# A change to a kernel

A Trainium2 kernel in raw Bass. Each change is traced through the code before it is run; then its result is given, and at the end why.

## The inputs

From the reference program:

~~~python
D_MODEL = 1024
BATCH = 1
SEQ = 256
DEPTH = 2
ATT_HEADS = 4
D_ATT = D_MODEL // 2
ATT_DV = D_ATT // ATT_HEADS
ATT_DK = ATT_DV // 2
CC_CH = D_MODEL // 4
CC_GROUPS = 4
CC_K = 31
SC_CH = D_MODEL // 4
SC_K = 3
D_MIX = D_ATT + CC_CH + SC_CH
Q_COLS = ATT_HEADS * 2 * ATT_DK
K_COLS = ATT_HEADS * 2 * ATT_DK
V_COLS = ATT_HEADS * ATT_DV
CC_COLS = 2 * CC_CH
SC_COLS = 3 * SC_CH
D_IN = Q_COLS + K_COLS + V_COLS + CC_COLS + SC_COLS
D_FF = ((8 * D_MODEL // 3 + 255) // 256) * 256
MEM_LEN = 256
XA_HEADS = 4
XA_HD = D_MODEL // XA_HEADS
Q_BLOCK = 128
EPS = 1e-6
kernel_name = "hymba_style_diffattn_conformer_shortconv_hybrid"
_drawn_inputs = setup_inputs
def setup_inputs(seed: int = 0) -> dict:
    key = jax.random.key(seed)
    ks = iter(jax.random.split(key, 40))
    def nrm(shape, scale):
        return jax.random.normal(next(ks), shape, jnp.float32) * scale
    def gain(shape):
        return 1.0 + nrm(shape, 0.02)
    L, D, F = DEPTH, D_MODEL, D_FF
    return {
        "x": nrm((BATCH, SEQ, D), 1.0),
        "mem": nrm((BATCH, MEM_LEN, D), 1.0),
        "ffn1_norm": gain((L, D)),
        "ffn1_w_gate": nrm((L, D, F), D ** -0.5),
        "ffn1_w_up": nrm((L, D, F), D ** -0.5),
        "ffn1_w_down": nrm((L, F, D), F ** -0.5),
        "mix_norm": gain((L, D)),
        "w_in": nrm((L, D, D_IN), D ** -0.5),
        "lam_q1": nrm((L, ATT_DK), 0.1),
        "lam_k1": nrm((L, ATT_DK), 0.1),
        "lam_q2": nrm((L, ATT_DK), 0.1),
        "lam_k2": nrm((L, ATT_DK), 0.1),
        "diff_subln": gain((L, ATT_DV)),
        "cc_dw": nrm((L, CC_K, CC_CH), CC_K ** -0.5),
        "cc_dw_b": nrm((L, CC_CH), 0.01),
        "cc_ln_g": gain((L, CC_CH)),
        "cc_ln_b": nrm((L, CC_CH), 0.01),
        "sc_dw": nrm((L, SC_K, SC_CH), SC_K ** -0.5),
        "w_out": nrm((L, D_MIX, D), D_MIX ** -0.5),
        "xa_norm": gain((L, D)),
        "mem_norm": gain((L, D)),
        "xa_wq": nrm((L, D, XA_HEADS * XA_HD), D ** -0.5),
        "xa_wkv": nrm((L, D, 2 * XA_HEADS * XA_HD), D ** -0.5),
        "xa_wo": nrm((L, XA_HEADS * XA_HD, D), D ** -0.5),
        "ffn2_norm": gain((L, D)),
        "ffn2_w_gate": nrm((L, D, F), D ** -0.5),
        "ffn2_w_up": nrm((L, D, F), D ** -0.5),
        "ffn2_w_down": nrm((L, F, D), F ** -0.5),
        "final_norm": gain((D,)),
    }
def setup_inputs(seed=0):
    import zlib
    import numpy as np
    out = dict(_drawn_inputs(seed))
    spreads = {}
    factors = {'ffn1_norm': 3.739,
     'lam_q1': 3.103,
     'lam_k2': 2.801,
     'diff_subln': 4.854,
     'cc_dw_b': 7.347,
     'cc_ln_g': 6.607,
     'cc_ln_b': 8.0,
     'xa_norm': 8.0,
     'mem_norm': 8.0,
     'ffn2_norm': 6.05,
     'final_norm': 2.745}
    for name, (base, spread) in spreads.items():
        noise = np.random.default_rng([zlib.crc32(name.encode()), seed]).standard_normal(out[name].shape)
        drawn = base * np.exp(spread * noise) if base else spread * noise
        out[name] = __import__('jax').numpy.asarray(drawn.astype(out[name].dtype))
    for name, factor in factors.items():
        out[name] = (out[name] * factor).astype(out[name].dtype)
    return out
~~~

## The kernel

This version passes the check below. Parts that the changes do not touch are left out, as marked.

~~~python
from contextlib import ExitStack
import concourse.bass as bass
from concourse import mybir
F32 = mybir.dt.float32
F32R = mybir.dt.float32r
BF16 = mybir.dt.bfloat16
ALU = mybir.AluOpType
ACT = mybir.ActivationFunctionType
AX_X = mybir.AxisListType.X
P = 128
EPS = 1e-6
NORMS = ("ffn1_norm", "mix_norm", "xa_norm", "ffn2_norm", "mem_norm")
D, T, L, F = 1024, 256, 2, 2816
# ... lines 14 to 16 left out
KD = D // P
TT = T // P
N = 512
CF = P
STEPS = F // CF
LAST = STEPS - 1
# ... lines 23 to 25 left out
SLOTS_H = 4
OUT_ORDER = (3, 2, 0, 1)
AHEAD = 0
PIECES = ((0, 4),)
FFN_BLOCKS = 3 * STEPS
MIDDLE = 11 + 8 + 4 + 4 + 4
# ... lines 32 to 38 stand in the diff
        for ks in head_parts(4 * l + 3 * f):
            for c in range(2):
                yield (stage, ("gu", c) + ks), 256 * (ks[1] - ks[0])
        for c in range(2, STEPS):
            for ks in ((0, 4), (4, 8)) if (l, f, c) == (0, 0, 2) else ((0, 8),):
                yield (stage, ("gu", c) + ks), 256 * (ks[1] - ks[0])
            if c < STEPS - 2:
                yield (stage, ("down", c - 2)), D
# ... lines 47 to 50 left out
    for stage, n in (("in", NIN), ("kv", NKV), ("out", NOUT), ("q", NQ), ("o", NO)):
# ... lines 52 to 54 left out
RING_BLOCKS = [((l,) + name, width) for l in range(L) for name, width in layer_blocks(l)]
INDEX = {name: i for i, (name, width) in enumerate(RING_BLOCKS)}
def ring_places():
    place, before, at = [], [], 0
    for i, (_, w) in enumerate(RING_BLOCKS):
        at = 0 if at + w > RING else at
# ... lines 61 to 66 left out
A_PAIR = (1, 0, 2, 3)
A_CC, A_SC, A_ATT = 0, 2, 4
C_GAIN = 0
C_SUB = C_GAIN + 8 * len(NORMS)
# ... lines 71 to 78 left out
NPAR = C_REST + 1
K_ID = 0
# ... lines 81 to 84 left out
class Signals:
    def __init__(self, sem, events):
        self.sem, self.order, self.n, self.next = sem, {e: i for i, e in enumerate(events)}, len(events), 0
# ... lines 88 to 92 left out
    def at(self, layer, event):
        return layer * self.n + self.order[event] + 1
def hymba_kernel(nc, x_d, mem_d, memT_d, w_d, par_d, const_d, fin_d, out_d):
    ctx = ExitStack()
    with ctx:
        def sb(name, shape, dt=F32):
            return ctx.enter_context(nc.sbuf_tensor(name, shape, dt))
        def sem(name):
            return ctx.enter_context(nc.semaphore(name))
# ... lines 102 to 112 left out
        a_hi, a_lo = a[:, :, 0, :], a[:, :, 1, :]
        m_hi = sb("m_hi", [P, KD, T], F32R)
        m_lo = sb("m_lo", [P, KD, T], F32R)
        hT_hi = sb("hT_hi", [P, SLOTS_H, T], F32R)
        hT_lo = sb("hT_lo", [P, SLOTS_H, T], F32R)
        const = sb("const", [P, NCONST])
        ident = const[:, K_ID:K_ID + P]
# ... lines 120 to 126 stand in the diff
        eps = sb("eps", [P, 8])
        ssq = sb("ssq", [P, 2, TT])
        var = sb("var", [P, TT])
        rinv = sb("rinv", [P, TT])
        ssm = sb("ssm", [P, TT])
        rmem = sb("rmem", [P, TT])
        junk = sb("junk", [P, D], BF16)
# ... lines 134 to 139 left out
        gu = scratch[:, 2 * T:4 * T].rearrange("p (b t) -> p b t", b=2)
        sg = scratch[:, 4 * T:5 * T]
        hT = scratch[:, 5 * T:6 * T]
        diag = scratch[:, 6 * T:7 * T]
# ... lines 144 to 153 left out
        acc = sb("acc", [P, 2, T])
# ... lines 155 to 177 left out
        gsub = sb("gsub", [P, 1])
        fing = gbc[:, :, :].rearrange("p t n -> p (t n)")
        y = vx
# ... lines 181 to 187 stand in the diff
        s_const = sem("const_loaded")
        s_mem = sem("mem_loaded")
        s_fing = sem("final_gain_loaded")
        s_par = sem("params_loaded")
        s_mraw = sem("memT_loaded")
        s_out = sem("out_stored")
# ... lines 194 to 196 left out
        s_blk = sem("block_multiplied")
# ... lines 198 to 207 left out
        s_ahi = sem("a_hi_ready")
        s_alo = sem("a_lo_ready")
        s_ssq = sem("ssq_ready")
        s_rinv = sem("rinv_ready")
        s_diag = sem("diag_ready")
        s_bc = sem("rinv_in_psum")
        s_rbc = sem("rinv_broadcast")
# ... lines 215 to 221 left out
        s_piece = sem("last_piece_summed")
        s_end = sem("last_x_updated")
        s_sqr = sem("last_squares_ready")
        s_bias = sem("last_bias_ready")
# ... lines 226 to 228 left out
        s_fin = [sem(f"final_ready{i}") for i in range(4)]
# ... lines 230 to 242 left out
        att_dve = signals("att_dve", ["lam2", "max0", "lam"] + [
# ... lines 244 to 255 left out
        def heads(l, stage):
            return [i for i, ((bl, bs, n), _) in enumerate(RING_BLOCKS)
                    if (bl, bs) == (l, stage) and (n in (0, 1, 2, 3) if stage in ("in", "q") else n[0] == "gu" and n[1] < 2)]
        def after_ffn(l, f):
            return heads(l, "in") if f == 0 else heads(l + 1, "ffn1") if l + 1 < L else []
        def last_of(l, stage):
            n = {"ffn1": ("last",), "ffn2": ("last",), "out": NOUT - 1, "o": NO - 1}[stage]
# ... lines 263 to 269 stand in the diff
        def chunk(l, f, c):
            return 2 * STEPS * l + STEPS * f + c + 1
        def gain(norm, k):
            c = C_GAIN + 8 * NORMS.index(norm) + k
            return par[:, c:c + 1]
        def col(c):
# ... lines 276 to 286 stand in the diff
            return bank[:, :].rearrange("p (k t) -> p k t", k=2)
        XA_S = (DB[0], DB[1], G[2], G[3])
        XA_PT = (DB[2], DB[3], G[0], G[1])
# ... lines 290 to 292 left out
        def _(sp):
# ... lines 294 to 312 left out
            def load(i):
                if BEFORE[i]:
                    sp.wait_ge(s_lo, BEFORE[i])
# ... lines 316 to 340 stand in the diff
                if (stage, n) == ("ffn1", ("down", 4)):
                    sp.dma_start(m_raw[:, :, :], memT_d).then_inc(s_mraw, 16)
                if (l, stage, n) == (0, "ffn1", ("down", 5)):
                    sp.dma_start(vx[:, :, :], mem_d.rearrange("(t p) n -> p t n", p=P)).then_inc(s_mem, 16)
# ... lines 345 to 354 stand in the diff
            def rsqrt(out, mean_sq, v, n):
                nc.gpsimd.tensor_tensor(v, mean_sq, eps[:, 0:n], ALU.add)
                pool.drain()
                return nc.gpsimd.tensor_tensor(out, v, half[:, 0:n], ALU.pow)
            nc.gpsimd.memset(ident, 1.0)
            pool.drain()
            nc.gpsimd.affine_select(ident, ident, [[-1, P]], ALU.is_equal, 0.0, base=0, channel_multiplier=1
# ... lines 362 to 366 left out
            nc.gpsimd.memset(eps[:, :], EPS).then_inc(s_init, 1)
            pool.wait_ge(s_x[3], 16)
            pool.dma_start(const[:, K_DIST:], const_d[:, K_DIST:]).then_inc(s_const, 16)
            pool.drain()
            def norm(l, phase):
# ... lines 372 to 374 left out
                rsqrt(rinv[:, :], var[:, :], var[:, :], TT).then_inc(s_rinv, 1)
            for l in range(L):
# ... lines 377 to 383 left out
                for t in range(TT):
                    squares = (att_act, att_dve)[t]
                    pool.wait_ge(squares.sem, squares.at(l, f"sso{t}"))
# ... lines 387 to 393 left out
        def _(act):
            A = nc.scalar.activation
            def split_block(i):
                if BEFORE[i]:
                    act.wait_ge(s_blk, BEFORE[i])
                act.wait_ge(w_in[i % LOADS], 16 * (i // LOADS + 1))
                A(w_hi[:, part(i)], w_raw[:, part(i)], ACT.Copy).then_inc(s_hi, 1)
            def split(l, stage, n):
                split_block(INDEX[l, stage, n] if stage[:3] == "ffn" else INDEX[l, stage, 0] + n)
# ... lines 403 to 419 stand in the diff
                    last.then_inc(s_ssq, 1)
            def norm_start(q):
                squares(q, 0)
                a_hi_part(q, range(4))
                squares(q, 1)
                a_hi_part(q, range(4, 8))
            def first_norm():
                parts = head_parts(0)
# ... lines 428 to 442 stand in the diff
                act.wait_ge(s_blk, gu_end(l, f, c))
                A(tail[:, :, :], GG[:, 2 * (c % 2):2 * (c % 2) + 2, T:], ACT.Copy).then_inc(s_tail, 1)
            def silu(l, f, c):
                act.wait_ge(s_gu, chunk(l, f, c))
                A(sg[:, :], gu[:, 0, :], ACT.Silu).then_inc(s_silu, 1)
            def hidden_hi(l, f, c):
                act.wait_ge(s_h, chunk(l, f, c))
                A(hT_hi[:, c % SLOTS_H, :], hT[:, :], ACT.Copy).then_inc(s_hhi, 1)
            def broadcast(l, f):
                act.wait_ge(s_bc, 2 * l + f + 1)
                A(rinv_bc[:, :], DB[0][:, 0:T], ACT.Copy, scale=float(CC)).then_inc(s_rbc, 1)
            def memory_hi(l, k):
                act.wait_ge(s_mraw, 16 * l + 16)
                A(m_hi[:, k, :], m_raw[:, k, :], ACT.Copy, scale=gain("mem_norm", k)).then_inc(s_mhi, 1)
# ... lines 457 to 497 left out
            def mixer(l):
# ... lines 499 to 502 left out
                act.wait_ge(s_blk, INDEX[l, "in", 0] + 4)
# ... lines 504 to 510 left out
                if l == 0:
                    act.wait_ge(s_mbc, 1)
                    A(rmem_bc[:, :], DB[3][:, 0:T], ACT.Copy, scale=float(CC)).then_inc(s_mrbc, 1)
                split(l, "in", 7)
                act.wait_ge(s_blk, INDEX[l, "in", 0] + 6)
# ... lines 516 to 531 left out
                def qk_copy(w, name):
                    act.wait_ge(s_blk, INDEX[l, "in", 0] + 9 + 2 * w)
# ... lines 534 to 550 left out
                act.wait_ge(s_blk, INDEX[l, "in", 0] + 13)
# ... lines 552 to 554 left out
                act.wait_ge(att_dve.sem, att_dve.at(l, "lam2"))
                A(elam[:, :], lam2[:, :], ACT.Exp).then_inc(att_act.sem, att_act.one("elam"))
                act.wait_ge(s_rmem, 1)
                def exp(u):
                    W = P * (u // HEADS + 1)
                    act.wait_ge(att_dve.sem, att_dve.at(l, f"max{u}"))
# ... lines 561 to 564 left out
                def o_copy(t):
                    act.wait_ge(att_pe.sem, att_pe.at(l, f"pv{HEADS * t + HEADS - 1}"))
# ... lines 567 to 569 left out
                for u in units:
                    split(l, "kv", u + 2)
                    if u == 5:
                        act.wait_ge(conv_pe.sem, conv_pe.at(l, "var"))
                        A(std[:, :], DB[3][:, 0:T], ACT.Sqrt, bias=eps[:, 0:1]).then_inc(conv_act.sem, conv_act.one("std"))
                    if u + 1 < len(units):
                        exp(u + 1)
                    if u == 5:
                        act.wait_ge(conv_dve.sem, conv_dve.at(l, "sc"))
                        A(a_hi[:, A_SC:A_SC + 2, :], accs[:, :, :], ACT.Copy).then_inc(conv_act.sem, conv_act.one("schi"))
                    if u == 7:
# ... lines 581 to 584 left out
                        A(a_hi[:, A_CC:A_CC + 2, :], sq[:, :, :], ACT.Copy).then_inc(conv_act.sem, conv_act.one("cchi"))
                    if u % 2:
                        act.wait_ge(s_blk, INDEX[l, "kv", 0] + u + 1)
                        ch = u // 2
                        for b in range(2):
                            if ch < 2:
                                last = A(kx_hi[:, 4 * ch + 2 * b:4 * ch + 2 * b + 2, :], pair(kv_banks(ch)[b]), ACT.Copy)
                            else:
                                last = A(vx_hi[:, b, (ch - 2) * N:(ch - 1) * N], kv_banks(ch)[b][:, :], ACT.Copy,
                                         scale=rmem[:, b:b + 1])
# ... lines 595 to 611 left out
                def o_hi(t):
                    act.wait_ge(att_pe.sem, att_pe.at(l, f"oT{t}"))
                    A(a_hi[:, A_ATT:, tok(t)], G[2 + t][:, :].rearrange("p (h t) -> p h t", h=HEADS), ACT.Copy,
                      scale=gsub[:, 0:1]).then_inc(att_act.sem, att_act.one(f"oT{t}"))
# ... lines 616 to 623 left out
            def cross(l):
# ... lines 625 to 627 left out
                def hq_hi_part(h):
                    act.wait_ge(s_blk, INDEX[l, "q", 0] + (4 if h < 2 else 6))
                    A(hq_hi[:, 2 * h:2 * h + 2, :], pair(G[h]), ACT.Copy).then_inc(xa_act.sem, xa_act.one(f"hq{h}"))
# ... lines 631 to 640 left out
                def oT_hi(h):
                    act.wait_ge(xa_pe.sem, xa_pe.at(l, f"pv{h}"))
                    A(a_hi[:, 2 * h:2 * h + 2, :], pair(XA_O[h]), ACT.Copy).then_inc(xa_act.sem, xa_act.one(f"oT{h}"))
# ... lines 644 to 659 left out
                split(l, "o", 3)
                pT_hi(3)
                oT_hi(2)
# ... lines 663 to 669 stand in the diff
                act.wait_ge(s_gain, 16 * l + 16)
                ffn(l, 0)
                act.wait_ge(s_par, 16 * l + 16)
                mixer(l)
# ... lines 674 to 698 stand in the diff
            def split_block(i):
                dve.wait_ge(s_hi, i)
                V.tensor_tensor(w_lo[:, part(i)], w_raw[:, part(i)], w_hi[:, part(i)].bitcast(F32), ALU.subtract
                                ).then_inc(s_lo, 1)
            def split(l, stage, n):
                split_block(INDEX[l, stage, n] if stage[:3] == "ffn" else INDEX[l, stage, 0] + n)
# ... lines 705 to 711 stand in the diff
                    xs = x[:, t, n * N:(n + 1) * N]
                    V.scalar_tensor_tensor(xs, DB[2 * n + t][:, :], factor, xs, ALU.mult, ALU.add
                                           ).then_inc(s_xup, 1)
# ... lines 715 to 717 left out
            def second_half(q):
                dve.wait_ge(s_blk, last_of(q // 4, LAST_STAGES[q % 4]) + 1)
# ... lines 720 to 724 left out
            def first_norm():
# ... lines 726 to 729 left out
                                ).then_inc(s_lo, 1)
                dve.wait_ge(s_gain, 16)
                parts = head_parts(0)
# ... lines 733 to 744 stand in the diff
                hidden(0, 0, 0)
                hidden_lo(0, 0, 0)
            def rinv_diag(l, f):
                dve.wait_ge(s_rinv, 4 * l + 3 * f + 1)
                for t in range(TT):
                    last = V.tensor_scalar(diag[:, tok(t)], ident, rinv[:, t:t + 1], None, ALU.mult)
                last.then_inc(s_diag, 1)
            def pair_sum(l, f, c):
                dve.wait_ge(s_tail, chunk(l, f, c))
                V.tensor_tensor(gu[:, :, :], GG[:, 2 * (c % 2):2 * (c % 2) + 2, 0:T], tail[:, :, :], ALU.add
                                ).then_inc(s_sum, 1)
# ... lines 756 to 762 left out
            def hidden(l, f, c):
                dve.wait_ge(s_silu, chunk(l, f, c))
                V.tensor_tensor(hT[:, :], gu[:, 1, :], sg[:, :], ALU.mult).then_inc(s_h, 1)
# ... lines 766 to 769 left out
            def memory_lo(l, k):
                dve.wait_ge(s_mhi, KD * l + k + 1)
                V.scalar_tensor_tensor(m_lo[:, k, :], m_raw[:, k, :], gain("mem_norm", k),
                                       m_hi[:, k, :].bitcast(F32), ALU.mult, ALU.subtract).then_inc(s_mlo, 1)
# ... lines 774 to 809 left out
            def mixer(l):
# ... lines 811 to 817 left out
                last.then_inc(att_dve.sem, att_dve.one("lam2"))
# ... lines 819 to 858 left out
                dve.wait_ge(s_blk, INDEX[l, "in", 0] + 7)
# ... lines 860 to 874 left out
                def kv_lo(ch):
# ... lines 876 to 884 left out
                    last.then_inc(att_dve.sem, att_dve.one(f"kvlo{ch}"))
                def scores(u):
# ... lines 887 to 900 left out
                    V.tensor_scalar(nmx[:, u % 2, :], mx[:, :], -SCALE, None, ALU.mult
                                    ).then_inc(att_dve.sem, att_dve.one(f"max{u}"))
                def combine(u):
# ... lines 904 to 912 left out
                    V.scalar_tensor_tensor(prob[:, 0:W], e_sb[:, u % 2, 0, 0:W], rden[:, 0:1],
                                           e_sb[:, u % 2, 1, 0:W], ALU.mult, ALU.subtract
                                           ).then_inc(att_dve.sem, att_dve.one(f"a{u}"))
                def o_squares(t):
# ... lines 917 to 920 left out
                    last.then_inc(att_dve.sem, att_dve.one(f"sso{t}"))
                def o_norm(t):
# ... lines 923 to 925 left out
                    last.then_inc(att_dve.sem, att_dve.one(f"on{t}"))
# ... lines 927 to 929 left out
                V.scalar_tensor_tensor(lam[:, :], elam[:, 0:1], col(C_INIT), elam[:, 1:2], ALU.add, ALU.subtract
                                       ).then_inc(att_dve.sem, att_dve.one("lam"))
                for u in units:
# ... lines 933 to 937 left out
                    if u == 1:
                        last.then_inc(conv_dve.sem, conv_dve.one("acc"))
# ... lines 940 to 966 left out
                def o_lo(t):
                    dve.wait_ge(att_act.sem, att_act.at(l, f"oT{t}"))
                    V.scalar_tensor_tensor(a_lo[:, A_ATT:, tok(t)], G[2 + t][:, :].rearrange("p (h t) -> p h t", h=HEADS),
                                           gsub[:, 0:1], a_hi[:, A_ATT:, tok(t)].bitcast(F32), ALU.mult, ALU.subtract
                                           ).then_inc(att_dve.sem, att_dve.one(f"oT{t}"))
# ... lines 972 to 1051 left out
            V.memset(acc[:, 1, :], 0.0).then_inc(s_zero, 1)
# ... lines 1053 to 1058 left out
            def update(p):
                t, lo, hi = ENDS[p]
                n = lo // N
                dve.wait_ge(s_piece, p + 1)
                V.scalar_tensor_tensor(x[:, t, lo:hi], DB[2 * n + t][:, lo - n * N:hi - n * N], 0.5, x[:, t, lo:hi],
                                       ALU.mult, ALU.add).then_inc(s_end, 1)
# ... lines 1065 to 1073 stand in the diff
                dve.drain()
            dve.wait_ge(s_fing, 16)
            update(0)
            dve.drain()
            gained(0, 0)
            dve.wait_ge(s_sqr, 1)
            V.tensor_scalar(fbias[:, 0:1], ssf[:, 0:1], EPS, None, ALU.add).then_inc(s_bias, 1)
            update(1)
            dve.drain()
# ... lines 1083 to 1097 stand in the diff
            TR = nc.tensor.transpose
            def weights(i):
                pe.wait_ge(s_lo, i + 1)
                return w_hi[:, part(i)], w_lo[:, part(i)]
            def product(out, hi, lo, whi, wlo, start, stop):
                M(out, hi, whi, start=start, stop=False)
                M(out, hi, wlo, start=False, stop=False)
                return M(out, lo, whi, start=False, stop=stop)
            def wide(l, stage, i, ahi, alo, banks, ks, cols=N, ready=None, between=None):
                whi, wlo = weights(INDEX[l, stage, i])
                for n, k in enumerate(ks):
                    if n == 2 and between is not None:
                        between()
                    if ready is not None:
                        pe.wait_ge(s_alo, ready + k + 1)
# ... lines 1113 to 1116 left out
                last.then_inc(s_blk, 1)
            def tall(l, stage, i, hi, lo, banks, ks, ready=None, between=None):
                whi, wlo = weights(INDEX[l, stage, i])
                for n, k in enumerate(ks):
                    if n == len(ks) // 2 and between is not None:
                        between()
                    if ready is not None:
                        pe.wait_ge(s_alo, ready + k + 1)
                    for d in range(4):
                        out = banks[d // 2][:, d % 2 * T:(d % 2 + 1) * T]
                        w = slice(n * N + d * P, n * N + (d + 1) * P)
                        M(out, whi[:, w], hi[:, k, :], start=k == 0 and d % 2 == 0, stop=False)
# ... lines 1129 to 1134 stand in the diff
                    if n == 1 and between is not None:
                        between()
                    for c in range(2):
                        w = slice(n * D + c * N, n * D + (c + 1) * N)
                        for t in range(TT):
                            last = product(DB[2 * c + t][:, :], hi[:, k, tok(t)], lo[:, k, tok(t)], whi[:, w],
                                           wlo[:, w], start and n == 0, False)
                last.then_inc(s_blk, 1)
            def last_down(q, hi, lo, ks):
                whi, wlo = weights(last_of(q // 4, LAST_STAGES[q % 4]))
                for c in range(2):
                    for n, k in enumerate(ks):
                        w = slice(n * D + c * N, n * D + (c + 1) * N)
                        for t in range(TT):
                            if (c, n, t) == (1, 1, 1):
                                pe.wait_ge(s_xup, 4 * q + 2)
                                x_transposes(q + 1, range(4))
                            last = product(DB[2 * c + t][:, :], hi[:, k, tok(t)], lo[:, k, tok(t)], whi[:, w],
                                           wlo[:, w], False, n == 1)
                    if c == 0:
                        last.then_inc(s_half, 1)
# ... lines 1156 to 1165 stand in the diff
                    last.then_inc(s_xT, 4)
            def second_transposes(q):
                pe.wait_ge(s_xup, 4 * q)
                x_transposes(q, range(4, 8))
# ... lines 1170 to 1174 left out
            def gate_up(l, f, c, ks, ready=None):
                for (bl, stage, n), _ in RING_BLOCKS:
                    if (bl, stage) == (l, f"ffn{f + 1}") and n[0:2] == ("gu", c) and n[2] <= ks[0] < n[3]:
                        k0, k1 = n[2:4]
                        whi, wlo = weights(INDEX[bl, stage, n])
                for k in ks:
                    if ready is not None:
                        pe.wait_ge(s_alo, ready + k + 1)
                    at = 2 * (k - k0) * P
                    gate, up = slice(at, at + P), slice(at + P, at + 2 * P)
                    both = a[:, k, :, :].rearrange("p a t -> p (a t)")
                    M(G[2 * (c % 2)], whi[:, gate], both, start=k == 0, stop=False)
                    M(G[2 * (c % 2) + 1], whi[:, up], both, start=k == 0, stop=False)
                    M(G[2 * (c % 2)][:, T:], wlo[:, gate], a[:, k, 0, :], start=False, stop=k == KD - 1)
                    last = M(G[2 * (c % 2) + 1][:, T:], wlo[:, up], a[:, k, 0, :], start=False, stop=k == KD - 1)
                    if k == k1 - 1:
                        last.then_inc(s_blk, 1)
            def transpose_pairs(src, banks, signals_, names):
                for b, bank in enumerate(banks):
                    for i in range(2):
                        for t in range(TT):
                            last = TR(bank[:, i * T + t * P:i * T + (t + 1) * P], src(t, 2 * b + i), ident)
                    if names[b]:
# ... lines 1198 to 1216 stand in the diff
                    hidden_ready(c)
# ... lines 1218 to 1225 stand in the diff
                down_chunk(STEPS - 3)
                hidden_ready(LAST)
                ks = ((STEPS - 2) % SLOTS_H, LAST % SLOTS_H)
                if q < 4 * L - 1:
                    last_down(q, hT_hi, hT_lo, ks)
                    return
                whi, wlo = weights(last_of(l, stage))
                for t, at, end in ENDS:
                    c = at // N
# ... lines 1235 to 1241 stand in the diff
                wide(l, "in", 4, a_hi, a_lo, G[2:4], range(4))
                pe.wait_ge(conv_dve.sem, conv_dve.at(l, "u"))
                transpose_pairs(lambda t, i: u_sb[:, t, i * P:(i + 1) * P], [DB[0]], conv_pe, ["uT"])
                if l == 0:
                    pe.wait_ge(s_mdiag, 1)
                    for t in range(TT):
                        last = M(DB[3][:, tok(t)], mean_w, std[:, tok(t)], start=True, stop=True)
# ... lines 1249 to 1268 left out
                def S(u):
                    t, h = u // HEADS, u % HEADS
                    W = P * (t + 1)
                    if u:
                        pe.wait_ge(att_dve.sem, att_dve.at(l, f"max{u - 1}"))
# ... lines 1274 to 1277 left out
                def aT(u):
                    pe.wait_ge(att_dve.sem, att_dve.at(l, f"a{u}"))
# ... lines 1280 to 1282 left out
                def pv(u):
                    t, h = u // HEADS, u % HEADS
                    pe.wait_ge(att_act.sem, att_act.at(l, f"aT{u}"))
                    if u == HEADS:
                        pe.wait_ge(att_act.sem, att_act.at(l, "o0"))
                    for k in range(t + 1):
                        last = M(G[3][:, h * DV:(h + 1) * DV], probT[:, 0, k, :], v_sb[:, k, h * DV:(h + 1) * DV],
                                 start=(k == 0), stop=(k == t))
                    last.then_inc(att_pe.sem, att_pe.one(f"pv{u}"))
                pe.wait_ge(att_act.sem, att_act.at(l, "kT"))
                S(0)
                pe.wait_ge(s_mlo, KD * (l + 1))
                def moment(event, src, bank):
                    if event == "mean":
                        pe.wait_ge(att_dve.sem, att_dve.at(l, "kvlo1"))
                    pe.wait_ge(conv_dve.sem, conv_dve.at(l, {"mean": "acc", "var": "sq"}[event]))
# ... lines 1299 to 1301 left out
                BETWEEN = {0: lambda: S(1), 4: lambda: moment("mean", acc, DB[2])}
                for u in units:
                    if u in (4, 6):
                        pe.wait_ge(att_dve.sem, att_dve.at(l, f"kvlo{u // 2 - 2}"))
# ... lines 1306 to 1308 left out
                    form(l, "kv", u, m_hi, m_lo, kv_banks(u // 2), range(4 * (u % 2), 4 * (u % 2) + 4),
                         between=BETWEEN.get(u))
                    if u:
                        pv(u - 1)
# ... lines 1313 to 1315 left out
                    if u + 2 < len(units):
                        S(u + 2)
                    if u == 4:
# ... lines 1319 to 1325 stand in the diff
                    for h in range(HEADS):
# ... lines 1327 to 1334 stand in the diff
                pe.wait_ge(att_dve.sem, att_dve.at(l, "oT1"))
                out(2)
                k = 2 * A_PAIR[3]
                last_down(4 * l + 1, a_hi, a_lo, (k, k + 1))
            def cross(l):
                pe.wait_ge(att_dve.sem, att_dve.at(l, "kvlo3"))
# ... lines 1341 to 1359 left out
                def pv(h):
                    pe.wait_ge(xa_dve.sem, xa_dve.at(l, f"pT{h}"))
                    for d in range(2):
                        out = XA_O[h][:, d * T:(d + 1) * T]
                        w = slice((2 * h + d) * P, (2 * h + d + 1) * P)
                        for k in range(2):
                            p = 2 * (h % 2) + k
                            M(out, vx_hi[:, k, w], p_hi[:, p, :], start=(d, k) == (0, 0), stop=False)
                            M(out, vx_hi[:, k, w], p_lo[:, p, :], start=False, stop=False)
                            last = M(out, vx_lo[:, k, w], p_hi[:, p, :], start=False, stop=(d, k) == (1, 1))
                    last.then_inc(xa_pe.sem, xa_pe.one(f"pv{h}"))
# ... lines 1371 to 1377 left out
                pv(0)
                S(2)
                pv(1)
                o(0, between=lambda: S(3))
                pT(2)
                o(1, between=lambda: (pT(3), pv(2)))
                pv(3)
# ... lines 1385 to 1397 stand in the diff
                mixer(l)
                cross(l)
                ffn(l, 1)
def kernel(**inputs):
# ... lines 1402 to 1409 left out
    at = 0
# ... lines 1411 to 1418 left out
    for l in range(L):
        def ffn(n):
            gate, up, down = (a[f"ffn{n}_w_{k}"][l] for k in ("gate", "up", "down"))
# ... lines 1422 to 1449 left out
    par = np.empty((L, P, NPAR), np.float32)
# ... lines 1451 to 1486 left out
~~~

## The check

Each version is built for the chip and then run in the instruction-level simulator with its race detector on. The run must end, and the outputs must be finite and agree with the reference within bounds. A version can fail by a data race, a semaphore race, a deadlock, NaN or inf, wrong values, a read of memory that it has not written, or a refusal by the build. The simulator fills memory that was never written with NaN and refuses most reads of bytes that still belong to an earlier tile.

## Change 1, to the kernel above

~~~diff
--- before.py
+++ after.py
@@ -32,7 +32,7 @@
 NB = 2 * FFN_BLOCKS + MIDDLE
 NIN, NKV, NOUT, NQ, NO = 13, 8, 4, 6, 4
 def head_parts(q):
-    return ((0, 2), (2, 4), (4, 6), (6, 8)) if q == 0 else ((0, 4), (4, 8))
+    return ((0, 1), (1, 2), (2, 4), (4, 6), (6, 8)) if q == 0 else ((0, 4), (4, 8))
 def layer_blocks(l):
     def ffn(f):
         stage = f"ffn{f + 1}"
@@ -120,7 +120,7 @@
         mean_w = const[:, K_MEAN:K_MEAN + P]
         par = sb("par", [P, NPAR])
         half = sb("half", [P, 8])
-        ssf = sb("ssf", [P, 4])
+        ssf = sb("ssf", [P, 5])
         fbias = sb("fbias", [P, 2])
         froot = sb("froot", [P, 2])
         over_dv = sb("over_dv", [P, 8])
@@ -181,7 +181,7 @@
         GG = ctx.enter_context(nc.psum_tensor("G", [P, 4, N], F32))
         G = [GG[:, i, :] for i in range(4)]
         DB = [ctx.enter_context(nc.psum_tensor(f"D{i}", [P, N], F32)) for i in range(4)]
-        s_x = [sem(f"x_loaded{i}") for i in range(4)]
+        s_x = [sem(f"x_loaded{i}") for i in range(len(head_parts(0)))]
         s_gain = sem("gains_loaded")
         s_mean = sem("mean_weights_loaded")
         s_id = sem("identity_made")
@@ -263,7 +263,7 @@
             return INDEX[l, stage, n]
         LAST_STAGES = ("ffn1", "out", "o", "ffn2")
         FACTORS = (0.5, 1.0, 1.0, 0.5)
-        ENDS = ((0, 0, N), (0, N, D), (1, 0, N), (1, N, D))
+        ENDS = ((0, 0, N), (0, N, D), (1, 0, N), (1, N, N + T), (1, N + T, D))
         def gu_end(l, f, c):
             ks = head_parts(4 * l + 3 * f)[-1] if c < 2 else (4, 8) if (l, f, c) == (0, 0, 2) else (0, 8)
             return INDEX[l, f"ffn{f + 1}", ("gu", c) + ks] + 1
@@ -276,11 +276,17 @@
             return par[:, c:c + 1]
         def tok(t):
             return slice(t * P, (t + 1) * P)
-        def xT(k):
+        def xT(k, q):
+            if q == 0:
+                return DB[k % 4][:, k // 4 * T:(k // 4 + 1) * T]
             bank, c = (G[2], DB[0], DB[2])[k // 2 if k < 4 else 2], (k - 4) // 2 if k > 5 else 0
             if k % 2:
                 bank = (G[3], DB[1], DB[3])[k // 2 if k < 4 else 2]
             return bank[:, c * T:(c + 1) * T]
+        STORED = ((0, 0, N), (0, N, D), (1, 0, 3 * P), (1, 3 * P, D))
+        def load_x(engine, p):
+            w = slice(P * head_parts(0)[p][0], P * head_parts(0)[p][1])
+            engine.dma_start(x[:, :, w], x_d[:, w].rearrange("(t p) n -> p t n", p=P)).then_inc(s_x[p], 16)
         def kv_banks(ch):
             return G[0:2] if ch % 2 == 0 else DB[2:4]
         def pair(bank):
@@ -316,25 +322,18 @@
                 src = source(i)
                 n = src.shape[1]
                 sp.dma_start(w_raw[:, part(i)].rearrange("p (a n) -> p a n", a=n), src).then_inc(w_in[i % LOADS], 16)
-            def load_gains(l):
-                sp.dma_start(par[:, 0:C_SUB], par_d[l:l + 1].rearrange("a p n -> (a p) n")[:, 0:C_SUB]
-                             ).then_inc(s_gain, 16)
             def load_par(l):
                 if l:
                     sp.wait_ge(s_alo, 32 * l)
-                    load_gains(l)
+                    sp.dma_start(par[:, 0:C_SUB], par_d[l:l + 1].rearrange("a p n -> (a p) n")[:, 0:C_SUB]
+                                 ).then_inc(s_gain, 16)
                 sp.dma_start(par[:, C_SUB:], par_d[l:l + 1].rearrange("a p n -> (a p) n")[:, C_SUB:]
                              ).then_inc(s_par, 16)
             for i, ((l, stage, n), _) in enumerate(RING_BLOCKS):
                 load(i)
-                if i == 0:
-                    load_gains(0)
-                if i in (1, 3, 5):
-                    q = (i + 1) // 2
-                    sp.dma_start(x[:, :, 2 * P * q:2 * P * (q + 1)],
-                                 x_d[:, 2 * P * q:2 * P * (q + 1)].rearrange("(t p) n -> p t n", p=P)
-                                 ).then_inc(s_x[q], 16)
-                if i == 7:
+                if i in (0, 2, 5, 7):
+                    load_x(sp, (0, 2, 5, 7).index(i) + 1)
+                if i == 9:
                     sp.dma_start(const[:, K_MEAN:K_DIST], const_d[:, K_MEAN:K_DIST]).then_inc(s_mean, 16)
                 if (l, stage, n) == (0, "ffn1", ("down", 0)):
                     load_par(0)
@@ -345,10 +344,10 @@
                 if (stage, n) == ("ffn2", ("down", 4)) and l + 1 < L:
                     load_par(l + 1)
             sp.dma_start(fing, fin_d).then_inc(s_fing, 16)
-            for t, n in ((0, 0), (0, 1), (1, 1)):
-                w = slice(n * N, (n + 1) * N)
-                sp.wait_ge(s_fin[2 * t + n], 1)
-                sp.dma_start(out_d[tok(t), w], y[:, t, w]).then_inc(s_out, 16)
+            for i in (0, 1, 3):
+                t, lo, hi = STORED[i]
+                sp.wait_ge(s_fin[i], 1)
+                sp.dma_start(out_d[tok(t), lo:hi], y[:, t, lo:hi]).then_inc(s_out, 16)
             sp.wait_ge(s_out, 2 * 16 * TT)
         @block.gpsimd
         def _(pool):
@@ -403,17 +402,19 @@
             def a_hi_part(q, ks):
                 for k in ks:
                     act.wait_ge(s_xT, 8 * q + k + 1)
-                    if k >= 6:
+                    if q == 0 and k >= 4:
+                        act.wait_ge(s_alo, k - 3)
+                    elif k >= 6:
                         act.wait_ge(s_alo, 8 * q + k - 1)
-                    A(a_hi[:, k, :], xT(k), ACT.Copy, scale=gain(NORMS[q % 4], k)).then_inc(s_ahi, 1)
+                    A(a_hi[:, k, :], xT(k, q), ACT.Copy, scale=gain(NORMS[q % 4], k)).then_inc(s_ahi, 1)
             def squares(q, n):
                 for t in range(TT):
                     act.drain()
                     if q:
                         act.wait_ge(s_xup, 4 * (q - 1) + 2 * n + t + 1)
                     elif t == 0:
-                        act.wait_ge(s_x[2 * n], 16)
-                        act.wait_ge(s_x[2 * n + 1], 16)
+                        for p in ((0, 1, 2), (3, 4))[n]:
+                            act.wait_ge(s_x[p], 16)
                     last = A(junk[:, 0:N], x[:, t, n * N:(n + 1) * N], ACT.Square, scale=D ** -0.5,
                              accum_out=ssq[:, n, t:t + 1])
                 if n == 1:
@@ -428,15 +429,15 @@
                 for p, ks in enumerate(parts):
                     a_hi_part(0, range(*ks))
                     split(0, "ffn1", ("gu", 1) + ks)
-                    if p < 3:
+                    if p + 1 < len(parts):
                         split(0, "ffn1", ("gu", 0) + parts[p + 1])
-                    if p in (1, 2):
-                        squares(0, p - 1)
+                    if p in (2, 3):
+                        squares(0, p - 2)
                 split(0, "ffn1", ("gu", 2, 0, 4))
                 copy_tail(0, 0, 0)
                 split(0, "ffn1", ("gu", 2, 4, 8))
+                split(0, "ffn1", ("down", 0))
                 broadcast(0, 0)
-                split(0, "ffn1", ("down", 0))
                 silu(0, 0, 0)
                 hidden_hi(0, 0, 0)
             def copy_tail(l, f, c):
@@ -663,7 +664,8 @@
                 oT_hi(3)
                 for i in heads(l, "ffn2"):
                     split_block(i)
-            act.dma_start(x[:, :, 0:2 * P], x_d[:, 0:2 * P].rearrange("(t p) n -> p t n", p=P)).then_inc(s_x[0], 16)
+            load_x(act, 0)
+            act.dma_start(par[:, 0:C_SUB], par_d[0:1].rearrange("a p n -> (a p) n")[:, 0:C_SUB]).then_inc(s_gain, 16)
             act.wait_ge(s_init, 1)
             A(junk[:, 0:8], eps[:, :], ACT.Silu)
             for l in range(L):
@@ -674,25 +676,26 @@
                 cross(l)
                 ffn(l, 1)
             A(junk[:, 0:8], eps[:, :], ACT.Sqrt)
-            def scaled(t, n):
-                w = slice(n * N, (n + 1) * N)
+            def scaled(i):
+                t, lo, hi = STORED[i]
                 act.wait_ge(s_recip, t + 1)
                 act.wait_ge(s_gained, t + 1)
-                A(y[:, t, w], y[:, t, w], ACT.Copy, scale=rinv[:, t:t + 1]).then_inc(s_fin[2 * t + n], 1)
+                A(y[:, t, lo:hi], y[:, t, lo:hi], ACT.Copy, scale=rinv[:, t:t + 1]).then_inc(s_fin[i], 1)
             for p, (t, lo, hi) in enumerate(ENDS):
                 act.drain()
                 act.wait_ge(s_end, p + 1)
                 A(junk[:, lo:hi], x[:, t, lo:hi], ACT.Square, scale=D ** -0.5, accum_out=ssf[:, p:p + 1]
                   ).then_inc(s_sqr, 1)
-                if p in (1, 3):
+                if p in (1, 4):
                     act.drain()
                     act.wait_ge(s_bias, t + 1)
                     A(froot[:, t:t + 1], ssf[:, p:p + 1], ACT.Sqrt, bias=fbias[:, t:t + 1]).then_inc(s_root, 1)
                 if p == 2:
-                    scaled(0, 1)
-            scaled(1, 0)
+                    scaled(1)
+            scaled(2)
             act.wait_ge(s_fin[2], 1)
-            act.dma_start(out_d[tok(1), 0:N], y[:, 1, 0:N]).then_inc(s_out, 16)
+            t, lo, hi = STORED[2]
+            act.dma_start(out_d[tok(t), lo:hi], y[:, t, lo:hi]).then_inc(s_out, 16)
         @block.vector
         def _(dve):
             V = nc.vector
@@ -705,7 +708,7 @@
             def a_lo_part(q, ks):
                 for k in ks:
                     dve.wait_ge(s_ahi, 8 * q + k + 1)
-                    V.scalar_tensor_tensor(a_lo[:, k, :], xT(k), gain(NORMS[q % 4], k),
+                    V.scalar_tensor_tensor(a_lo[:, k, :], xT(k, q), gain(NORMS[q % 4], k),
                                            a_hi[:, k, :].bitcast(F32), ALU.mult, ALU.subtract).then_inc(s_alo, 1)
             def x_update(n, factor):
                 for t in range(TT):
@@ -733,12 +736,12 @@
                 for p, ks in enumerate(parts):
                     a_lo_part(0, range(*ks))
                     split(0, "ffn1", ("gu", 1) + ks)
-                    if p < 3:
+                    if p + 1 < len(parts):
                         split(0, "ffn1", ("gu", 0) + parts[p + 1])
+                split(0, "ffn1", ("gu", 2, 0, 4))
+                pair_sum(0, 0, 0)
                 dve.wait_ge(s_id, 1)
                 rinv_diag(0, 0)
-                split(0, "ffn1", ("gu", 2, 0, 4))
-                pair_sum(0, 0, 0)
                 split(0, "ffn1", ("gu", 2, 4, 8))
                 pair_scale(0, 0, 0)
                 split(0, "ffn1", ("down", 0))
@@ -1065,9 +1068,9 @@
             def gained(t, n):
                 w = slice(n * N, (n + 1) * N)
                 return V.tensor_tensor(y[:, t, w], x[:, t, w], fing[:, w], ALU.mult)
-            def scaled(t, n):
-                w = slice(n * N, (n + 1) * N)
-                V.tensor_scalar(y[:, t, w], y[:, t, w], rinv[:, t:t + 1], None, ALU.mult).then_inc(s_fin[2 * t + n], 1)
+            def scaled(i):
+                t, lo, hi = STORED[i]
+                V.tensor_scalar(y[:, t, lo:hi], y[:, t, lo:hi], rinv[:, t:t + 1], None, ALU.mult).then_inc(s_fin[i], 1)
             def inverse(t):
                 dve.wait_ge(s_root, t + 1)
                 V.reciprocal(rinv[:, t:t + 1], froot[:, t:t + 1]).then_inc(s_recip, 1)
@@ -1083,15 +1086,16 @@
             gained(0, 1).then_inc(s_gained, 1)
             update(2)
             inverse(0)
-            scaled(0, 0)
+            scaled(0)
             update(3)
-            dve.wait_ge(s_sqr, 3)
-            V.tensor_scalar(fbias[:, 1:2], ssf[:, 2:3], EPS, None, ALU.add).then_inc(s_bias, 1)
+            update(4)
+            dve.wait_ge(s_sqr, 4)
+            V.tensor_scalar(fbias[:, 1:2], ssf[:, 2:3], ssf[:, 3:4], EPS, ALU.add, ALU.add).then_inc(s_bias, 1)
             dve.drain()
             gained(1, 1)
             gained(1, 0).then_inc(s_gained, 1)
             inverse(1)
-            scaled(1, 1)
+            scaled(3)
         @block.tensor
         def _(pe):
             M = nc.tensor.matmul
@@ -1129,6 +1133,17 @@
                         M(out, whi[:, w], lo[:, k, :], start=False, stop=False)
                         last = M(out, wlo[:, w], hi[:, k, :], start=False, stop=k == KD - 1 and d % 2 == 1)
                 last.then_inc(s_blk, 1)
+            def first_down(l, stage, i, hi, lo, ks, between):
+                whi, wlo = weights(INDEX[l, stage, i])
+                for c in range(2):
+                    for n, k in enumerate(ks):
+                        w = slice(n * D + c * N, n * D + (c + 1) * N)
+                        for t in range(TT):
+                            last = product(DB[2 * c + t][:, :], hi[:, k, tok(t)], lo[:, k, tok(t)], whi[:, w], wlo[:, w],
+                                           n == 0, False)
+                    if c == 0:
+                        between()
+                last.then_inc(s_blk, 1)
             def down(l, stage, i, hi, lo, ks, start, between=None):
                 whi, wlo = weights(INDEX[l, stage, i])
                 for n, k in enumerate(ks):
@@ -1156,10 +1171,10 @@
                 last.then_inc(s_blk, 1)
             def x_transposes(q, ks):
                 if q == 0:
-                    pe.wait_ge(s_x[ks[0] // 2], 16)
+                    pe.wait_ge(s_x[[p[0] for p in head_parts(0)].index(ks[0])], 16)
                 for k in ks:
                     for t in range(TT):
-                        last = TR(xT(k)[:, tok(t)], x[:, t, k * P:(k + 1) * P], ident)
+                        last = TR(xT(k, q)[:, tok(t)], x[:, t, k * P:(k + 1) * P], ident)
                     if k < 4 or q == 0:
                         last.then_inc(s_xT, 1)
                 if ks[-1] == 7 and q:
@@ -1198,19 +1213,23 @@
                         last.then_inc(signals_.sem, signals_.one(names[b]))
             def ffn(l, f):
                 stage, q = f"ffn{f + 1}", 4 * l + 3 * f
-                for k in range(0, KD, 2):
-                    if k == 2 and q:
+                parts = head_parts(0) if q == 0 else [(k, k + 2) for k in range(0, KD, 2)]
+                for p, ks in enumerate(parts):
+                    if p == 1 and q:
                         second_transposes(q)
-                    gate_up(l, f, 0, range(k, k + 2), ready=8 * q)
-                    if q == 0 and k + 2 < KD:
-                        x_transposes(q, range(k + 2, k + 4))
-                    gate_up(l, f, 1, range(k, k + 2))
-                if q == 0:
-                    pe.wait_ge(s_mean, 16)
-                pe.wait_ge(s_diag, 2 * l + f + 1)
-                for t in range(TT):
-                    last = M(DB[0][:, tok(t)], mean_w, diag[:, tok(t)], start=True, stop=True)
-                last.then_inc(s_bc, 1)
+                    gate_up(l, f, 0, range(*ks), ready=8 * q)
+                    if q == 0 and p + 1 < len(parts):
+                        x_transposes(q, range(*parts[p + 1]))
+                    gate_up(l, f, 1, range(*ks))
+                def rinv_broadcast():
+                    if q == 0:
+                        pe.wait_ge(s_mean, 16)
+                    pe.wait_ge(s_diag, 2 * l + f + 1)
+                    for t in range(TT):
+                        last = M(DB[0][:, tok(t)], mean_w, diag[:, tok(t)], start=True, stop=True)
+                    last.then_inc(s_bc, 1)
+                if q:
+                    rinv_broadcast()
                 def hidden_ready(c):
                     pe.wait_ge(s_hlo, chunk(l, f, c))
                 def down_chunk(c):
@@ -1218,8 +1237,13 @@
                     down(l, stage, ("down", c), hT_hi, hT_lo, (c % SLOTS_H,), c == 0)
                 for c in range(2, STEPS):
                     pe.wait_ge(s_sum, chunk(l, f, c - 2))
-                    for ks in ((0, 4), (4, 8)) if (q, c) == (0, 2) else ((0, 8),):
-                        gate_up(l, f, c, range(*ks))
+                    if (q, c) == (0, 2):
+                        gate_up(l, f, c, range(0, 2))
+                        rinv_broadcast()
+                        gate_up(l, f, c, range(2, 4))
+                        gate_up(l, f, c, range(4, 8))
+                    else:
+                        gate_up(l, f, c, range(0, 8))
                     if c < STEPS - 2:
                         down_chunk(c - 2)
                 down_chunk(STEPS - 4)
@@ -1235,7 +1259,7 @@
                     for n, k in enumerate(ks):
                         w = slice(n * D + at, n * D + end)
                         last = product(DB[2 * c + t][:, at - c * N:end - c * N], hT_hi[:, k, tok(t)], hT_lo[:, k, tok(t)],
-                                       whi[:, w], wlo[:, w], False, n == 1)
+                                       whi[:, w], wlo[:, w], False, n == 1 and end % N == 0)
                     last.then_inc(s_piece, 1)
             def mixer(l):
                 first_blocks(l, "in", 4 * l + 1, wide)
@@ -1319,7 +1343,10 @@
                         moment("var", sq, DB[3])
                 def out(i, between=None):
                     k = 2 * A_PAIR[i]
-                    down(l, "out", i, a_hi, a_lo, (k, k + 1), i == 0, between=between)
+                    down(l, "out", i, a_hi, a_lo, (k, k + 1), False, between=between)
+                def columns_free():
+                    pv(7)
+                    pe.wait_ge(att_dve.sem, att_dve.at(l, "kvlo3"))
                 def o_transposes(t):
                     norms = (att_act, att_dve)[t]
                     pe.wait_ge(norms.sem, norms.at(l, f"on{t}"))
@@ -1327,8 +1354,8 @@
                         last = TR(G[2 + t][:, h * P:(h + 1) * P], on_sb[:, t, h, :], ident)
                     last.then_inc(att_pe.sem, att_pe.one(f"oT{t}"))
                 pe.wait_ge(conv_dve.sem, conv_dve.at(l, "sclo"))
-                pe.wait_ge(att_dve.sem, att_dve.at(l, "kvlo3"))
-                out(0, between=lambda: pv(7))
+                k = 2 * A_PAIR[0]
+                first_down(l, "out", 0, a_hi, a_lo, (k, k + 1), columns_free)
                 o_transposes(0)
                 pe.wait_ge(conv_dve.sem, conv_dve.at(l, "cclo"))
                 out(1, between=lambda: o_transposes(1))
@@ -1385,13 +1412,14 @@
                 o(2)
                 pe.wait_ge(xa_dve.sem, xa_dve.at(l, "oT3"))
                 last_down(4 * l + 2, a_hi, a_lo, (6, 7))
-            def warm(n):
+            def warm(n, cols=T):
                 for _ in range(n):
-                    M(DB[3][:, 0:T], acc[:, 0, 0:P], acc[:, 1, :], start=True, stop=True)
+                    M(DB[3][:, 0:cols], acc[:, 0, 0:P], acc[:, 1, 0:cols], start=True, stop=True)
             pe.wait_ge(s_zero, 1)
-            warm(5)
+            warm(3)
+            warm(1, P)
             pe.wait_ge(s_id, 1)
-            x_transposes(0, range(2))
+            x_transposes(0, range(1))
             warm(1)
             for l in range(L):
                 ffn(l, 0)
~~~

### Trace

1. The hunks, in order.
- `head_parts(0)`: five parts (1,1,2,2,2 k-tiles); ring blocks 0–9 replace 0–7.
- `ssf` gets 5 columns; `s_x` gets 5 semaphores.
- `ENDS`: the last piece splits into (1,512,768) and (1,768,1024).
- `xT(k, q)`: at q = 0, bank `DB[k % 4]`, half `k // 4`. `STORED` and `load_x` are new.
- SP: x parts after loads 0, 2, 5, 7; mean weights after load 9; layer 0 gains move to the ACT queue; stores follow `STORED`.
- ACT: new `s_alo` wait, squares over five `s_x`, `down 0` split before `broadcast`, new final scaling.
- DVE: `pair_sum` before `rinv_diag`; final five updates.
- PE: `first_down`, `rinv_broadcast` inside chunk 2, five final pieces with a changed `stop`, shorter warm-up.

2. Block order. `layer_blocks` yields gu0(0,1)=0, gu1(0,1)=1, gu0(1,2)=2, up to gu1(6,8)=9, gu2(0,4)=10, gu2(4,8)=11, down0=12. ACT splits 1, then 2, 3, … 8, 9, 10, 11, 12. DVE does the same, after the first `s_lo` increment in `first_norm`. `weights(i)` waits for `s_lo` at `i + 1`, so counts match. `gu_end(0,0,0)` uses `head_parts(0)[-1]` = (6,8), which exists. `source`, `LOADS`, `RING` and `BEFORE` are left out, so reuse of `w_in` semaphores with two more small blocks cannot be settled from the printed lines.

3. x loads. Part starts are 0, 1, 2, 4, 6. `x_transposes(0, range(2, 4))` finds index 2 and waits for `s_x[2]`, columns 256–511. `squares(0, 0)` waits for parts 0, 1, 2 (columns 0–511) and `squares(0, 1)` for 3, 4 (512–1023). They are reached at p = 2 and p = 3. Pool's `s_x[3]` still exists and only starts a constant load. Correct.

4. Do two transposes in one DB bank collide with readers at q = 0? k = 0 and k = 4 share DB0. PE issues transposes 4, 5 after `gate_up(l, f, 0, range(2, 4), ready=0)`, whose last wait is `s_alo >= 4`; both readers of k = 0..3 are then done. Transposes 6, 7 follow `s_alo >= 6`. ACT reading k = 4 against DVE reading k = 0: `act.wait_ge(s_alo, k - 3)` gives 1, so the DVE read is done. k = 7 waits for 4, DVE's k = 3. Within a pair, k = 4 and 5 are in different banks. Closed.

5. Gains. ACT's DMA raises `s_gain` to 16. SP's later one is behind `sp.wait_ge(s_alo, 32 * l)`, and DVE's first `a_lo` follows `dve.wait_ge(s_gain, 16)`. The two increments are ordered.

6. Can chunk 2 deadlock? PE waits for `s_sum` 1. DVE splits block 10, then `pair_sum` waits for `s_tail`, which ACT gives after c = 0 is multiplied. PE then runs k = 0, 1 of block 10 and waits for `s_mean` and `s_diag`. DVE's `rinv_diag` needs `s_rinv`, which derives from squares ACT issued earlier. PE writes DB0, ACT's `broadcast` reads it. ACT splits 11 and 12 first; neither needs the broadcast, as far as printed. `gate_up(range(2, 4))` finds block (0,4) again with `k0 = 0`, and only k = 3 increments `s_blk`. DB0 is free: PE already waited for `s_alo` 8. No cycle.

7. `first_down`. c = 0 writes DB0, DB1; c = 1 writes DB2, DB3 after `columns_free` waits for `kvlo3`. The wait for `kvlo3` no longer precedes DB0 and DB1. `kv_banks` uses only G[0:2] and DB[2:4], and the moments use DB[2] and DB[3]. The score banks and the call of `aT(7)` are in left-out lines, so who last reads DB0 and DB1 is not printed; the older order also wrote them before `pv(7)`, but after `kvlo3`. A wait on `a7` in `aT(7)`, if issued there, would imply exp(7) finished. Operand k = 2, 3 is the SC pair, behind `sclo`. Each bank gets start at n == 0, and `out(i)` then passes False. Nothing printed breaks.

8. Final arithmetic. Pieces 0, 1 feed row block 0; 2, 3, 4 feed block 1. `s_sqr` 4 covers `ssf[2]` and `ssf[3]`; `fbias[1] = ssf[2] + ssf[3] + EPS`, with a legal `[P,1]` fp32 scalar and an immediate. At p = 4 the root adds `ssf[4]`. Stores: (0,0,512), (0,512,1024), (1,0,384), (1,384,1024) tile the output; four DMAs give `s_out` 64. `scaled(2)` waits for `s_gained` 2, after `gained(1, 0)`. Values and counts agree.

9. Final pieces in PSUM. PE loop: piece 2 writes DB[1] (c = 0, t = 1). Piece 3: at = 512, c = 1, t = 1, bank DB[3], columns 0–255. Piece 4: at = 768, c = 1, t = 1, bank DB[3], columns 256–511. In the older `ENDS`, pieces used DB0, DB2, DB1, DB3, one bank each.

10. What orders DVE against piece 4? After piece 3, `last.then_inc(s_piece, 1)` makes 4. PE goes straight on to six matmuls per piece (two k, three products) into DB[3]; no wait stands between pieces. DVE's `update(3)` does `dve.wait_ge(s_piece, p + 1)` = 4, then reads `DB[3][:, 0:256]`. `update(4)` waits for 5, but only after `update(3)`. So PE's write of columns 256–511 and DVE's read of columns 0–255 are unordered in one bank, on all 128 partitions.

11. Are disjoint columns enough? The Trainium skill's PSUM page states that a TensorE write and a VectorE read in the same bank × quadrant collide even at disjoint columns, raise an error and mostly return wrong data; hardware does not arbitrate. The changed `stop` (`n == 1 and end % N == 0`: False for 768, True for 1024) leaves the group open through piece 3 but orders nothing. Hardware allows a synchronised mid-group read; this one is not synchronised with the following writes.

12. Could timing hide it? DVE may be held by `inverse(0)` and `scaled(0)` until piece 4 ends, but no semaphore guarantees it. Elsewhere the code separates by bank: `s_half` lets DVE read DB0/DB1 while PE writes DB2/DB3, and `pair_sum` waits for `s_tail` before reading the banks ACT read.

13. The warm-up: `warm(1, P)` and the later `warm(1)` write DB3 before transpose 3, on PE alone. Harmless.

14. Weighing. The unordered access of DB[3] in steps 9–11 is independent of left-out lines and is the only fault the printed lines establish. Remaining doubt lies in whether disjoint columns of one bank are reported. The forecast is a data race of the bank-conflict kind, between the last PE piece and `update(3)`.

Verdict before the run: it fails with a data race (chance of passing: 30 in 100).

### Result

The version failed with a data race.

~~~text
PsumBankConflict: PSUM bank conflict (core 0): DVE READ(D3) and the earlier PE WRITE(D3) both use PSUM bank 7, partitions 0-31, and nothing orders them: the earlier instruction is PE instruction #6325 and engine DVE is only synchronized with PE instructions through #6319.
Prior Instruction I-11724 :  PE Matmult out=[dt.float32@D3_set+256:[[512, 128], [1, 256]]] in=[dt.float32r@w_hi_set+5888:[[6144, 128], [1, 256]], dt.float32r@hT_lo_set+384:[[1024, 128], [1, 128]]] start_tensor_calc=False stop_tensor_calc=True tile_size=(128, 128) tile_position=(0, 0)  update:S[last_piece_summed]++1
Current Instruction I-4732 : DVE TensorScalarPtr wait:S[last_piece_summed]>=4 out=[dt.float32@x_set+1536:[[2048, 128], [1, 256]]] in=[dt.float32@D3_set:[[512, 128], [1, 256]], 0.5, dt.float32@x_set+1536:[[2048, 128], [1, 256]]] op0=AluOpType.mult reverse0=False op1=AluOpType.add reverse1=False apply_transpose=False is_tensor_scalar_addr=False is_scalar_tensor_tensor=True is_tensor_tensor_scan=False negate_second_output=False  update:S[last_x_updated]++1
~~~

## Trying a fix

Steps 9 to 11 found this fault. The DVE instruction is `update(3)`, waiting for `last_piece_summed` at 4 and reading D3 columns 0-255; PE #6325 is the final matmul of piece 4, at `D3_set+256`. DVE must wait for count 5, leaving the split accumulation and five updates intact.

~~~diff
--- before.py
+++ after.py
@@ -1063,5 +1063,5 @@
                 t, lo, hi = ENDS[p]
                 n = lo // N
-                dve.wait_ge(s_piece, p + 1)
+                dve.wait_ge(s_piece, p + 1 if hi % N == 0 else p + 2)
                 V.scalar_tensor_tensor(x[:, t, lo:hi], DB[2 * n + t][:, lo - n * N:hi - n * N], 0.5, x[:, t, lo:hi],
                                        ALU.mult, ALU.add).then_inc(s_end, 1)
~~~

Only piece 3 ends inside a bank, so `update(3)` now waits for 5, the last increment of `s_piece`, and no PE write to D3 remains. PE waits for no DVE update between pieces, so no cycle arises. Pieces 0 to 2 keep their separate banks. The `stop=False` at columns 0-255 matches what `gate_up` already does in its banks. `inverse` likely ends in a drain ahead of `scaled(3)`. Chance of passing: 90 in 100.

The patched version passed the check.

The run confirms that waiting for 5 removes the conflict; the patched version was not run on a chip. The patch cures the fault: no PE write to `DB[3]` follows that count. It gives up the overlap of `update(3)` with piece 4's matmuls and keeps the five updates.

## Why change 1 failed

The deciding rule is from the Trainium skill's PSUM page: two engines may not use one bank × quadrant at the same time, whatever the columns. Before the change, each final piece had its own bank, in the order DB0, DB2, DB1, DB3, so a wait for that piece's count was enough.

A chip would be harmed too when the two overlap: the page measures a `PSUM_COLLISION` error and mostly wrong read data, even at disjoint columns.

The trace in hindsight. The forecast was right. Steps 9 to 11 decided it and hold. Step 14's doubt, whether disjoint columns of one bank are reported, is settled by the message.

Steps 2, 6 and 7 rested partly on left-out lines: ring reuse (`LOADS`, `BEFORE`), the waits behind `s_rinv`, and the last readers of DB0 and DB1 before `first_down`. Step 12's reading of `s_half` also depends on an unprinted DVE wait. The patched version keeps the ring, `rinv_broadcast`, `first_down`, `STORED` and `stop` changes, so the check found no fault in them. No second fault showed.

To carry over. When a PSUM result is split into pieces that are signalled separately, check whether the next piece's matmuls write the same bank and quadrant. If they do, a wait on the earlier piece's semaphore alone does not make an access by VectorE or ScalarE safe, even at disjoint columns: those matmuls must be ordered before that access or after it.
